# A change to a kernel

A Trainium2 kernel in Tile. Each change is traced through the code before it is run; then its result is given, and at the end why.

## The inputs

From the reference program:

~~~python
D_MODEL = 2048
BATCH = 1
SEQ = 256
DEPTH = 1
MIX_WIDTH = D_MODEL
SB_HEADS = 8
SB_HEAD_DIM = 128
SB_WIDTH = SB_HEADS * SB_HEAD_DIM
SB_BLOCK = 128
SSD_HEADS = 16
SSD_HEAD_DIM = 64
SSD_WIDTH = SSD_HEADS * SSD_HEAD_DIM
SSD_GROUPS = 2
SSD_STATE = 128
SSD_CONV = 4
SSD_CHUNK = 128
SSD_CONV_DIM = SSD_WIDTH + 2 * SSD_GROUPS * SSD_STATE
IN_PROJ_DIM = 3 * SB_WIDTH + SSD_WIDTH + SSD_CONV_DIM + SSD_HEADS
PEER_HEADS = 8
PEER_N_KEYS = 128
PEER_N_EXPERTS = PEER_N_KEYS * PEER_N_KEYS
PEER_KEY_DIM = 256
PEER_HALF = PEER_KEY_DIM // 2
PEER_TOPK = 16
PEER_TOKEN_BLOCK = 128
RMS_EPS = 1e-6
kernel_name = "hymba_sb_ssd_peer_block"
_drawn_inputs = setup_inputs
def setup_inputs(seed: int = 0) -> dict:
    key = jax.random.key(seed)
    ks = jax.random.split(key, 20)
    f32 = jnp.float32
    nrm = lambda k, shape, sc: jax.random.normal(k, shape, f32) * sc
    gain = lambda k, shape: 1.0 + 0.02 * jax.random.normal(k, shape, f32)
    dt0 = jnp.exp(jax.random.uniform(ks[8], (DEPTH, SSD_HEADS), f32, float(np.log(1e-3)), float(np.log(1e-1))))
    return {
        "x": jax.random.normal(ks[0], (BATCH, SEQ, D_MODEL), f32),
        "attn_norm": gain(ks[1], (DEPTH, D_MODEL)),
        "w_in": nrm(ks[2], (DEPTH, D_MODEL, IN_PROJ_DIM), D_MODEL ** -0.5),
        "sb_q_norm": gain(ks[3], (DEPTH, SB_HEAD_DIM)),
        "sb_k_norm": gain(ks[4], (DEPTH, SB_HEAD_DIM)),
        "conv_w": nrm(ks[5], (DEPTH, SSD_CONV, 1, SSD_CONV_DIM), SSD_CONV ** -0.5),
        "conv_b": nrm(ks[6], (DEPTH, SSD_CONV_DIM), 0.02),
        "dt_bias": jnp.log(jnp.expm1(dt0)),
        "a_log": jnp.log(jax.random.uniform(ks[9], (DEPTH, SSD_HEADS), f32, 1.0, 16.0)),
        "d_skip": gain(ks[10], (DEPTH, SSD_HEADS)),
        "sb_out_norm": gain(ks[11], (DEPTH, SB_WIDTH)),
        "ssd_out_norm": gain(ks[12], (DEPTH, SSD_WIDTH)),
        "w_out": nrm(ks[13], (DEPTH, MIX_WIDTH, D_MODEL), MIX_WIDTH ** -0.5),
        "ffn_norm": gain(ks[14], (DEPTH, D_MODEL)),
        "peer_query": nrm(ks[15], (DEPTH, D_MODEL, PEER_HEADS * PEER_KEY_DIM), D_MODEL ** -0.5),
        "peer_sub_keys": nrm(ks[16], (DEPTH, PEER_HEADS, 2, PEER_N_KEYS, PEER_HALF), PEER_HALF ** -0.5),
        "peer_down": nrm(ks[17], (DEPTH, PEER_N_EXPERTS, D_MODEL), D_MODEL ** -0.5),
        "peer_up": nrm(ks[18], (DEPTH, PEER_N_EXPERTS, D_MODEL), (PEER_HEADS * PEER_TOPK) ** -0.5),
    }
def setup_inputs(seed=0):
    import zlib
    import numpy as np
    out = dict(_drawn_inputs(seed))
    spreads = {}
    factors = {'attn_norm': 2.771,
     'sb_q_norm': 8.0,
     'sb_k_norm': 8.0,
     'conv_b': 4.12,
     'd_skip': 176.818,
     'sb_out_norm': 17.598,
     'ssd_out_norm': 16.497,
     'ffn_norm': 31.361}
    for name, (base, spread) in spreads.items():
        noise = np.random.default_rng([zlib.crc32(name.encode()), seed]).standard_normal(out[name].shape)
        drawn = base * np.exp(spread * noise) if base else spread * noise
        out[name] = __import__('jax').numpy.asarray(drawn.astype(out[name].dtype))
    for name, factor in factors.items():
        out[name] = (out[name] * factor).astype(out[name].dtype)
    return out
~~~

## The kernel

This version passes the check below. Parts that the changes do not touch are left out, as marked.

~~~python
from contextlib import ExitStack
import concourse.bass as bass
import concourse.tile as tile
from concourse import mybir
from concourse._compat import with_exitstack
F32 = mybir.dt.float32
F32R = mybir.dt.float32r
BF = mybir.dt.bfloat16
HF = mybir.dt.float16
I32 = mybir.dt.int32
U32 = mybir.dt.uint32
AF = mybir.ActivationFunctionType
OP = mybir.AluOpType
AX = mybir.AxisListType
PSUM = bass.MemoryType.PSUM
P = 128
T = 256
D = 2048
ND = D // P
H = 8
SH = 16
NK = 128
TOPK = 16
EPS = 1e-6
CAP = 80.0
NEG = -3.0e38
RUNS = [(a, TOPK // (a + 1)) for a in range(8)]
NCAND = sum(n for _, n in RUNS) + 8
C_ATTN = 0
C_FFN = 16
C_QN = 32
C_KN = 33
C_CW = 34
C_CB = C_CW + 48
C_SBO = C_CB + 12
C_SSO = C_SBO + 8
C_DSK = C_SSO + 8
NCOLS = C_DSK + 8
K_ID = 0
K_ONE = 128
K_NEG1 = 256
K_NT = 384
K_TU = 512
K_M = 640
K_MN = 1024
K_EPS = 1408
K_1 = 1409
K_I50 = 1410
K_ST = K_I50 + NCAND
NST = 64
K_MK = K_ST + NST
K_CP = K_MK + 3
K_BT = K_CP + 9 * P
K_HV = K_BT + 9 * P
K_LO = K_HV + P
NCONST = K_LO + 2
NE = NK * NK
NDN = 16
NSC = NK - NDN
SPC = (15, 15, 10, 10, 6, 6, 6, 6, 22)
CAPS = (17, 17, 12, 12, 7, 7, 7, 7, 25)
LC = len(CAPS) - 1
BASE = [sum(CAPS[:k]) for k in range(LC + 1)]
SIDES = (((0, 1), (2, 3)), ((0, 3), (2, 1)), ((0, 2), (1, 3)))
PHASE = (0, 0, 0, 0, 1, 1, 2, 2)
NTS = sum(CAPS)
NDT = SPC[0] + SPC[1]
NTH = sum(SPC[2:LC])
NTD = NTS - sum(SPC)
GENERAL = True
LOOK = 2
AHEAD = 5
LOOKT = 3
BUFD = (4, 6, 7)
LOOK2 = 1
G2T = 4
GX = 3
CR = 2.0
CLAG = 2
IR = 1.0
ILAG = 2
YR = 2
YC = 2
YT = 16
GR = 1.0
KP = 0
GW = 3
GLAG = 1
ZLAG = 4
OLAG = 7
TF = 10
XZ = 12
HU = 3
GU = 5
DU = 7
DN = 30
NE0 = 8
NPG = 4
YF = 3
HNP = 16
YP = 3
FR = (0.2, 0.35)
FLAG = 6
DLAG = 5
DLOOK = 4
RES0 = 14
NA = 4
TD = -3
HY = 1
FILL = (0,) * 16
PLP = 3
NCX = 2
NCY = 2
EV = 1
EF = (3, 1)
LP = 5
SDG = 5
XW = (1, 5)
XS = (4, 12)
XP = 0
CL = (1, 5, 16)
XQ = 3
SHA = 0.0
SHB = 0.0
SHC = 0.0
NRAW = 3
NHI = 3
NLO = 2
FIRST = 5
DSC = 5
PACE = ("dve", "pool", "act", "sp")
DKQ = 3
@with_exitstack
def tile_block(ctx: ExitStack, tc: tile.TileContext, xT, w_f, w_v, w_dt, w_o, w_q, sk, dnt, down, up,
               cols, hcols, cst, sel, sel2_, out):
    nc = tc.nc
    cp = ctx.enter_context(tc.tile_pool(name="cp", bufs=1))
    st = ctx.enter_context(tc.tile_pool(name="st", bufs=2))
    wk = ctx.enter_context(tc.tile_pool(name="wk", bufs=2))
    ps = ctx.enter_context(tc.tile_pool(name="ps", bufs=3, space=PSUM))
    dr = ctx.enter_context(tc.tile_pool(name="dr", bufs=1, space=bass.MemoryType.DRAM))
    def rot(name, tag, n, dt=F32):
        return cp.tile([P, n], dt, tag=tag, bufs=1, name=name)
    big = [rot(f"big{k}", f"b{k}", 4096) for k in range(4)]
    colt = rot("colt", "colt", NCOLS + 35)
    ident = rot("ident", "ident", P)
    misc = rot("misc", "misc", 2 + NCAND)
    iota = cp.tile([P, NK, G2T], BF, name="iota")
    gi = cp.tile([P, 5, T], BF, tag="gi", bufs=1, name="gi")
# ... lines 150 to 153 left out
    h_dram = dr.tile([P, ND, T], F32, name="h_dram")
    g_dram = dr.tile([NE + P, T], F32, name="g_dram")
    zd_dram = dr.tile([NDN * P, T], F32, name="zd_dram")
    hn_dram = dr.tile([P, 2 * ND * T], F32, name="hn_dram")
# ... lines 158 to 164 left out
    def slot(i, off=0, n=4096):
        return big[i][:, off:off + n]
    def oslot(i, off=0, n=4096):
        return odd[:, i * 4096 + off:i * 4096 + off + n]
    def w3(ap, b):
        return ap.rearrange("p (a b) -> p a b", b=b)
# ... lines 171 to 173 left out
    def ps_mm(name, shape=(P, T)):
        return ps.tile(list(shape), F32, tag="mm", bufs=3, name=name)
    def ps_at(name, shape=(P, T)):
        return ps.tile(list(shape), F32, tag="at", bufs=2, name=name)
    def ps_ms(name, shape=(P, T)):
        return ps.tile(list(shape), F32, tag="ms", bufs=3, name=name)
    def wtile(shape, name, dt=F32):
        return wk.tile(shape, dt, tag="w", bufs=6, name=name)
    def wide(name, shape=(P, 2 * T), dt=F32):
        return wk.tile(list(shape), dt, tag="v", bufs=2, name=name)
# ... lines 184 to 189 left out
    def raw_tile(name):
        return st.tile([P, 1024], F32, tag="raw", bufs=NRAW, name=f"raw_{name}")
    bufs = {"raw": NRAW, "hi": NHI, "lo": NLO}
    def split(raw, name, th="hi", tl="lo"):
        hi = st.tile([P, 1024], F32R, tag=th, bufs=bufs[th], name=f"hi_{name}")
        lo = st.tile([P, 1024], F32R, tag=tl, bufs=bufs[tl], name=f"lo_{name}")
        marks["act"] = nc.scalar.activation(hi, raw, AF.Copy).ins
        lo_count[0] += share[0]
        pool = lo_count[0] >= 1
        lo_count[0] -= pool
        eng = nc.gpsimd if pool else nc.vector
        marks["pool" if pool else "dve"] = eng.tensor_tensor(lo, raw, hi.bitcast(F32), op=OP.subtract).ins
        return hi, lo
    def load(src, name):
        raw = raw_tile(name)
        marks["sp"] = nc.sync.dma_start(raw, src).ins
        return split(raw, name)
    n_plain = [0]
    def load_plain(src, name, go):
        n = len(items)
        def get():
            tag = ("raw", "hi")[n_plain[0] % 2]
            n_plain[0] += 1
            raw = st.tile([P, 1024], F32, tag=tag, bufs=bufs[tag], name=f"raw_{name}")
            marks["sp"] = nc.sync.dma_start(raw, src).ins
            return raw
        fetches[n] = get
        items.append(((lambda: (fetched.pop(n),)), go))
    def mm_plain(acc, raw, mv, k):
        for j in range(8):
            marks["pe"] = nc.tensor.matmul(acc, raw[:, j * P:(j + 1) * P], mv[:, k * 8 + j, :], start=(k + j == 0), stop=(k * 8 + j == ND - 1)).ins
            if fine[0] and j in (1, 4, 6):
                work()
    def after(n, fn):
        due.append([n, fn])
    def tick():
        with ExitStack() as es:
            for k in PACE:
                if k in marks:
                    es.enter_context(tc.issue_after(marks[k]))
            work()
    def work():
        for g in list(bg):
            if next(g, "end") == "end":
                bg.remove(g)
        for e in list(due):
            e[0] -= 1
            if e[0] <= 0:
                due.remove(e)
                e[1]()
    def drain(g):
        for _ in g:
            pass
        if g in bg:
            bg.remove(g)
# ... lines 245 to 247 left out
    def stream(items, upto=None, only=None):
        n = len(items) if upto is None else upto
        i = stream.pos
        while i < n:
            for k in range(i, i + AHEAD):
                if k in fetches:
                    fetched[k] = fetches.pop(k)()
                elif k not in fetched and k not in loaded:
                    break
            for k in range(i, min(i + 1 + look[0], only or len(items))):
                if k not in loaded:
                    loaded[k] = items[k][0]()
            items[i][1](*loaded.pop(i))
            i += 1
            tick()
        stream.pos = i
# ... lines 264 to 266 left out
    def mm_half(acc, ah, al, hf, hi, lo, start, stop):
        for j in range(8):
            d = hf * 8 + j
            w = hi[:, j * P:(j + 1) * P]
            nc.tensor.matmul(acc, w, ah[:, d, :], start=(start and j == 0), stop=False)
            nc.tensor.matmul(acc, w, al[:, d, :], start=False, stop=False)
            if fine[0] and j % 4 == 3:
                work()
        for j in range(8):
            d = hf * 8 + j
            nc.tensor.matmul(acc, lo[:, j * P:(j + 1) * P], ah[:, d, :], start=False, stop=(stop and j == 7))
    def add_proj(src, get_h, name, done, order=(0, 1), get_acc=ps_mm, loader=None, keep=None):
        keep = {} if keep is None else keep
        for k in order:
            def go(hi, lo, k=k):
                if "acc" not in keep:
                    keep["acc"] = get_acc(name)
                    keep["n"] = 0
                ah, al = get_h()
                keep["n"] += 1
                mm_half(keep["acc"], ah, al, k, hi, lo, keep["n"] == 1, keep["n"] == 2)
                if keep["n"] == 2:
                    done(keep["acc"])
            if loader:
                items.append(((lambda k=k: loader(k)), go))
            else:
                items.append(((lambda k=k: load(src[:, k * 8:k * 8 + 8, :], f"{name}_{k}")), go))
        return keep
    def split_wide(dst_h, dst_l, src, eng):
        nc.scalar.activation(dst_h, src, AF.Copy)
        eng.tensor_tensor(dst_l, src, dst_h.bitcast(F32), op=OP.subtract)
    def split_gain(dst_h, dst_l, src, gain):
        nc.scalar.activation(dst_h, src, AF.Copy, scale=gain)
        nc.vector.scalar_tensor_tensor(dst_l, src, gain, dst_h.bitcast(F32), op0=OP.mult, op1=OP.subtract)
    def inv_rms(r, acc, n):
        nc.scalar.activation(r, acc, AF.Sqrt, bias=eps_c[0:r.shape[0]], scale=1.0 / n)
        nc.vector.reciprocal(r, r)
# ... lines 304 to 344 left out
    R = slice(0, SH)
    R3 = slice(0, 96)
    def parts3(dst, src):
        nc.vector.tensor_copy(dst[0:SH, :], src)
        nc.vector.tensor_tensor(t3f[R, :], src, dst[0:SH, :], op=OP.subtract)
        nc.vector.tensor_copy(t3[R, :], t3f[R, :])
        nc.vector.tensor_copy(dst[32:32 + SH, :], t3[R, :])
        nc.vector.tensor_tensor(t3f[R, :], t3f[R, :], t3[R, :], op=OP.subtract)
        nc.vector.tensor_copy(dst[64:64 + SH, :], t3f[R, :])
    def load_x(i):
        nc.sync.dma_start(xt[:, 2 * i:2 * i + 2, :], xT[:, 2 * i:2 * i + 2, :])
# ... lines 356 to 371 left out
    def x_stats():
        acc = ps_ms("xss")
        for q in range(4):
            nc.tensor.matmul(acc, ones, sqw[0][:, q * T:(q + 1) * T], start=(q == 0), stop=(q == 3))
        inv_rms(xinv, acc, D)
        nc.gpsimd.iota(oslot(1, 0, NK * G2T).bitcast(I32).rearrange("p (a b) -> p a b", b=G2T),
                       pattern=[[1, NK], [0, G2T]], base=0, channel_multiplier=0)
        nc.gpsimd.tensor_copy(iota.rearrange("p a b -> p (a b)"), oslot(1, 0, NK * G2T).bitcast(I32))
    def get_x():
        return xh, xl
    def xbc_done(f, acc):
        if f == 0:
            after(XQ, lambda: (x_stats(), xbc_evac(0, acc)))
        elif f == 1:
            after(XQ - 1, lambda: xbc_evac(1, acc))
        else:
            if f == 2:
                share[0] = SHA
            xbc_evac(f, acc)
    def xbc_evac(f, acc):
        xp = wide(f"xp{f}", (P, T + 3))
        nc.gpsimd.memset(xp[:, 0:3], 0.0)
        nc.vector.tensor_tensor(xp[:, 3:T + 3], acc, xinv, op=OP.mult)
        cv = wtile([P, T], f"cv{f}")
        cw = C_CW + 4 * f
        nc.scalar.activation(cv, xp[:, 3:T + 3], AF.Identity, bias=colt[:, C_CB + f:C_CB + f + 1], scale=colt[:, cw + 3:cw + 4])
        for j in range(3):
            nc.vector.scalar_tensor_tensor(cv, xp[:, j:j + T], colt[:, cw + j:cw + j + 1], cv, op0=OP.mult, op1=OP.add)
        nc.scalar.activation(xbc[:, f, :], cv, AF.Silu)
    for f in range(12):
        add_proj(w_f[16 + f], get_x, f"xb{f}", lambda acc, f=f: xbc_done(f, acc))
    def dt_load(k):
        raw = raw_tile(f"dt{k}")
        nc.gpsimd.memset(raw, 0.0)
        nc.scalar.dma_start(w3(raw, P)[:, :, 0:SH], w_dt[:, k * 8:k * 8 + 8, :])
        return split(raw, f"dt{k}")
# ... lines 408 to 527 left out
    def dt_done(acc):
        gens["ssd"] = ssd(acc)
        share[0] = SHB
        bg.append(gens["ssd"])
    add_proj(None, get_x, "dt", dt_done, loader=dt_load)
    def kq_sums(f0):
        j = f0 // 4
        for g in range(4):
            nc.tensor.matmul(gens["kqss"][32 * g:32 * g + 32, :], strip[:, 31 - j:63 - j], z_sb[:, (f0 + g) % 8, :],
                             start=(j == 0), stop=(j == 3), tile_position=(0, 32 * g))
    def kq_done(f, acc):
        if f == 0:
            gens["kqss"] = ps_ms("kqss")
        nc.vector.tensor_tensor(kq[:, f, :], acc, xinv, op=OP.mult)
        nc.scalar.activation(z_sb[:, f % 8, :], kq[:, f, :], AF.Square)
        if f % 4 == 3:
            after(DKQ, lambda: kq_sums(f - 3))
        if f == 15:
            gens["att"] = attention()
            bg.append(gens["att"])
    for f in range(16):
        add_proj(w_f[f], get_x, f"kq{f}", lambda acc, f=f: kq_done(f, acc))
    def attention():
        nc.vector.tensor_scalar(gq, colt[:, C_QN:C_QN + 1], colt[:, C_KN:C_KN + 1], P ** -0.5, op0=OP.mult, op1=OP.mult)
        for _ in range(DKQ + 1):
            yield
        while gens["ssd"] in bg:
            yield
        inv_rms(r16, gens["kqss"], P)
# ... lines 557 to 578 left out
        W = [w3(a, 384) for a in aw]
        A = [w3(a, 384) for a in ab_]
        def qn(h):
            bc = ps_at(f"qb{h}")
            nc.tensor.matmul(bc, sel2[:, h * P:(h + 1) * P], r163, start=True, stop=True)
            nc.vector.scalar_tensor_tensor(kq[:, 8 + h, :], kq[:, 8 + h, :], gq, bc, op0=OP.mult, op1=OP.mult)
        def logits(h):
            lg = ps_at(f"lg{h}", (P, 384))
            nc.tensor.matmul(lg[:, 0:T], kq[:, h, 0:P], kq[:, 8 + h, :], start=True, stop=True)
            nc.tensor.matmul(lg[:, T:384], kq[:, h, P:T], kq[:, 8 + h, P:T], start=True, stop=True)
            w = W[h // 4][:, h % 4, :]
            nc.vector.scalar_tensor_tensor(w[:, 0:T], lg[:, 0:T], invk[:, h:h + 1], mn_c[:, 0:T], op0=OP.mult, op1=OP.add)
            nc.vector.scalar_tensor_tensor(w[:, T:384], lg[:, T:384], invk[:, 16 + h:17 + h], mn_c[:, 0:P], op0=OP.mult, op1=OP.add)
        def keep_logs(g):
            nc.scalar.activation(ab_[g], aw[g], AF.Abs)
            nc.scalar.activation(ab_[g], ab_[g], AF.Exp, scale=-1.0)
            nc.scalar.activation(ab_[g], ab_[g], AF.Ln, bias=one_c)
            nc.vector.scalar_tensor_tensor(ab_[g], aw[g], 0.0, ab_[g], op0=OP.max, op1=OP.add)
        def later(h):
            w = W[h // 4][:, h % 4, :]
            a = A[h // 4][:, h % 4, :]
            l2 = ps_at(f"lt{h}", (P, 384))
            nc.tensor.matmul(l2, nt_c, a, start=True, stop=False)
            nc.tensor.matmul(l2[:, P:T], neg1, a[:, T:384], start=False, stop=True)
            nc.vector.tensor_tensor(w, w, l2, op=OP.add)
        def weigh(h):
            w = W[h // 4][:, h % 4, :]
            oo = ps_ms(f"oo{h}")
            nc.tensor.matmul(oo, v_sb[:, 0, h * P:(h + 1) * P], w[:, 0:T], start=True, stop=False)
            nc.tensor.matmul(oo[:, P:T], v_sb[:, 1, h * P:(h + 1) * P], w[:, T:384], start=False, stop=True)
            nc.vector.tensor_copy(oT[:, h, :], oo)
# ... lines 610 to 629 left out
        for h in range(0, H, 2):
            while f"v{h // 4}" not in gens:
                yield
            weigh(h)
# ... lines 634 to 638 left out
    def v_item(cc, d2):
        def go(hi, lo):
            if d2 == 0:
                gens["va"] = [ps_mm(f"v{cc}{tt}", (P, 512)) for tt in range(2)]
            va = gens["va"]
            for tt in range(2):
                for part, mv in ((xh, hi), (xl, hi), (xh, lo)):
                    for j in range(2):
                        d = 2 * d2 + j
                        nc.tensor.matmul(va[tt], part[:, d, tt * P:(tt + 1) * P], mv[:, j * 512:(j + 1) * 512],
                                         start=(d2 == 0 and j == 0 and part is xh and mv is hi),
                                         stop=(d == ND - 1 and mv is lo))
            if d2 == 7:
                for tt in range(2):
                    nc.scalar.activation(v_sb[:, tt, cc * 512:(cc + 1) * 512], va[tt], AF.Copy, scale=xcol[:, tt:tt + 1])
                gens[f"v{cc}"] = True
        items.append((lambda: load(w_v[cc, :, 2 * d2:2 * d2 + 2, :], f"v{cc}{d2}"), go))
    for cc in range(2):
        for d2 in range(8):
            v_item(cc, d2)
    def z_done(f, acc):
        if f == 0:
            gens["mhl"] = None
        nc.vector.tensor_tensor(z_sb[:, f, :], acc, xinv, op=OP.mult)
        nc.scalar.activation(z_sb[:, f, :], z_sb[:, f, :], AF.Silu)
        nc.vector.tensor_tensor(yT[:, f, :], yT[:, f, :], z_sb[:, f, :], op=OP.mult)
        g = f // 4
        if f % 4 == 0:
            gens[f"s{g}"] = mix(yT, range(4 * g, 4 * g + 4), C_SSO, 8, f"s{g}")
        next(gens[f"s{g}"])
        if f % 4 == 3:
            bg.append(gens[f"s{g}"])
    def mhl():
        if gens.get("mhl") is None:
            gens["mhl"] = rot("mhl", "hn", 8192, F32R)
        return gens["mhl"]
# ... lines 675 to 705 left out
    for f in range(8):
        add_proj(w_f[28 + f], get_x, f"z{f}", lambda acc, f=f: z_done(f, acc))
    def get_mix():
        return w3(mhl()[:, 0:4096], T), w3(mhl()[:, 4096:8192], T)
    def hg():
        if "hg" not in gens:
            gens["hg"] = rot("hg", "lo", 8192)
        return w3(gens["hg"][:, 0:4096], T)
# ... lines 714 to 733 left out
    for d in range(FIRST):
        add_proj(w_o[d], get_mix, f"wo{d}", lambda acc, d=d: wo_done(d, acc), order=(1,), keep=firsts[d])
    for d in range(FIRST, ND):
        add_proj(w_o[d], get_mix, f"wo{d}", lambda acc, d=d: wo_done(d, acc))
    def rest(n):
        for _ in range(n):
            yield
# ... lines 741 to 780 left out
    def q_done(hc, acc):
# ... lines 782 to 786 left out
        def scores():
# ... lines 788 to 799 left out
            if hc % 4 == 3 or hc == 13:
# ... lines 801 to 804 left out
                if hc == 15:
                    bg.append(listing())
        after(DSC, scores)
    def get_hn():
        return w3(gens["hnl"][:, 0:4096], T), w3(gens["hnl"][:, 4096:8192], T)
    def dn_done(i, acc):
        ge = wtile([P, T], f"ge{i}")
        nc.scalar.activation(ge, acc, AF.Gelu)
        after(SDG, lambda: nc.sync.dma_start(zd_dram[i * P:(i + 1) * P, :], ge))
    def dense(i):
        keep = {}
        for k in range(2):
            def go(raw, k=k):
                if k == 0:
                    keep["acc"] = ps_mm(f"dn{i}")
                mm_plain(keep["acc"], raw, xt, k)
                if k:
                    dn_done(i, keep["acc"])
            load_plain(dnt[i][:, k * 8:k * 8 + 8, :], f"dn{i}_{k}", go)
    def query(hc):
        keep = {}
        for k in range(2):
            def go(raw, k=k):
                if k == 0:
                    keep["acc"] = ps_mm(f"pq{hc}")
                mm_plain(keep["acc"], raw, hg(), k)
                if k:
                    q_done(hc, keep["acc"])
            load_plain(w_q[hc][:, k * 8:k * 8 + 8, :], f"pq{hc}_{k}", go)
    n_fill = 0
    for hc in range(16):
# ... lines 836 to 841 left out
        def pairs(v):
            v = v.rearrange("p t (h c) k -> p t h c k", c=2)
            return v[:, :, hs, 0, :], v[:, :, hs, 1, :]
        def heads(v):
            return v.rearrange("p (t h) k -> p t h k", t=2)[:, :, hs, :]
# ... lines 847 to 856 left out
        def both(v):
            return v.rearrange("p (t h) k -> p t h k", t=2)[:, :, h, :]
# ... lines 859 to 891 left out
    def bfs(o, n):
        return s1[:, o:o + n * NK // 2].bitcast(BF).rearrange("p (a b) -> p a b", b=NK)
# ... lines 894 to 904 left out
    idx_t = cp.tile([P, 2 * NTS + NTD + 1], I32, name="idx")
# ... lines 906 to 909 left out
    TT, TS = nc.vector.tensor_tensor, nc.vector.tensor_scalar
    def list_consts():
        nc.gpsimd.tensor_copy(iota_c, iota50.unsqueeze(2).to_broadcast([P, NCAND, TOPK]))
        nc.gpsimd.dma_start(s1[:, 0:1152].bitcast(BF), cst[:, K_CP:K_HV])
        nc.gpsimd.dma_start(s1[:, 1152:1280].bitcast(BF), cst[:, K_M:K_M + 2 * P])
        nc.gpsimd.dma_start(s1[:, 1280:1344].bitcast(BF), cst[:, K_HV:K_LO])
        nc.gpsimd.dma_start(lop, cst[:, K_LO:K_LO + 2])
    def at(v, n=NK):
        return v.unsqueeze(1).to_broadcast([P, n, G2T])
    def counts(cnt):
# ... lines 920 to 923 left out
        while t0 < T or q:
            credit += CR
            while q and q[0][0] <= step - CLAG:
                _, t, B, O = q.pop(0)
                for k in range(G2T):
                    nc.tensor.matmul(cnt[:, t // 64, :], B[:, :, k], O[:, :, k], start=(t % 64 + k == 0), stop=(t % 64 + k == 63))
            while t0 < T and credit >= 1 and len(q) < 5:
                credit -= 1
                if (t0 // G2T) % 3 == 2:
                    w = wide(f"cBO{t0}", (P, 2, NK, G2T), BF)
                    B, O = w[:, 0], w[:, 1]
                else:
                    B, O = wtile([P, NK, G2T], f"cB{t0}", BF), wtile([P, NK, G2T], f"cO{t0}", BF)
# ... lines 937 to 1077 left out
    def inverse(ip):
# ... lines 1079 to 1082 left out
        while c0 < NK or q:
            credit += IR
            while q and q[0][0] <= step - ILAG:
                _, c, B, A, A2 = q.pop(0)
                for k in range(G2T):
                    nc.tensor.matmul(ip, B[:, :, k], A[:, 1, :, k], start=(c + k == 0), stop=False)
                    nc.tensor.matmul(ip, B[:, :, k], A2[:, :, k], start=False, stop=(c + k == NK - 1))
            while c0 < NK and credit >= 1 and len(q) < 2:
                credit -= 1
                cs = slice(c0, c0 + G2T)
                B = wtile([P, NK, G2T], f"iB{c0}", BF)
                A2 = wtile([P, NTS, G2T], f"iA{c0}", BF)
                A = wide(f"iA{c0}", (P, 2, NTS, G2T), BF)
# ... lines 1096 to 1104 left out
    def gates():
        def onehots(t0):
            ts_ = slice(t0, t0 + G2T)
            B = wtile([P, NK, G2T], f"B_{t0}", BF)
            O = wtile([P, NK, G2T], f"O_{t0}", BF)
            A = wide(f"A_{t0}", (P, 2, NK, G2T), HF)
            TT(B, iota, at(i2T[:, ts_]), op=OP.is_equal)
            TT(O, iota, at(i1T[:, ts_]), op=OP.is_equal)
            nc.gpsimd.tensor_tensor(B, B, at(pT[:, ts_]), op=OP.mult)
            TT(A, O.unsqueeze(1).to_broadcast([P, 2, NK, G2T]), gT[:, :, ts_].unsqueeze(2).to_broadcast([P, 2, NK, G2T]), op=OP.mult)
            return t0, B, A
        def products(t0, B, A):
# ... lines 1117 to 1123 left out
            if o == P - G2T:
                h = t0 // P
                def put(c):
                    cs = slice(16 * c, 16 * c + 16)
                    nc.sync.dma_start(g_dram[0:NE].rearrange("(i p) t -> p i t", p=P)[:, cs, h * P:(h + 1) * P],
                                        gbuf[c // 2][:, c % 2 * 16:c % 2 * 16 + 16, :])
                gens["put"] = [lambda c=c: put(c) for c in (4, 5, 6, 7, 0, 1, 2, 3)]
                gens["last"] = h
        credit = 0.0
        q = []
        t0 = 0
        while t0 < T or q:
            if gens.get("put"):
                gens["put"].pop(0)()
                yield from rest(GW if t0 < T else GX)
                continue
            credit += GR
            while q and (len(q) > GLAG or t0 == T):
                products(*q.pop(0))
            while t0 < T and credit >= 1:
                credit -= 1
                q.append(onehots(t0))
                t0 += G2T
            yield
        while gens.get("put"):
            gens["put"].pop(0)()
            yield from rest(GX)
    def gated(n):
        while not gens.get("last") or len(gens["put"]) > n:
            work()
    def prepare():
        z = wtile([P, T], "zrow")
        nc.gpsimd.memset(z, 0.0)
        nc.gpsimd.dma_start(g_dram[NE:NE + P, :], z)
        for k in range(HNP):
            yield from rest(YP)
            c = slice(8192 // HNP * k, 8192 // HNP * (k + 1))
            nc.sync.dma_start(hn_dram[:, c], gens["hnl"][:, c].bitcast(F32))
# ... lines 1162 to 1168 left out
    def mixed(*runs):
        return [j for _, j in sorted(((i + 0.5 + 0.01 * r) / len(run), j) for r, run in enumerate(runs) for i, j in enumerate(run))]
# ... lines 1171 to 1193 left out
    def regions():
        lo_t = rot("raws", "lo", 8192)
        ring.extend(lo_t[:, 2048 * k:2048 * (k + 1)] for k in range(4))
    def pump(most=99):
        while most and pos[0] < len(gathers):
            what, j = gathers[pos[0]]
            if not ring:
                return
            where[what, j] = ring.pop(0)
            pos[0] += 1
            most -= 1
# ... lines 1205 to 1209 left out
    def row(what, j):
        return where[what, j]
    def release(what, j):
        ring.append(where.pop((what, j)))
        pump()
    def zh(n, w=P):
        if n < 4:
            return part["xa"][:, 3584 + P * n:3584 + P * n + w]
        if n < XZ:
            return part["zr"][:, P * (n - 4):P * (n - 4) + w]
        n -= XZ
        if n == 0:
            gated(2)
        if n < 32:
            return held("zh", "b0")[:, P * n:P * n + w]
        return held("zh2", "b1")[:, P * (n - 32):P * (n - 32) + w]
    def held(name, tag, dt=F32):
        if name not in part:
            part[name] = rot(name, tag, 4096, dt)
        return part[name]
    def zc(r):
        if r < 16:
            return held("zc", "xb")[:, T * r:T * (r + 1)]
        return part["xa"][:, 2048 + T * (r - 16):2048 + T * (r - 15)]
    def zd(j):
        n = dn_of[j]
        o = max(NTH - XZ - 32, 0) * P + sum(T if kind[i] == LC else P for i, m in dn_of.items() if m < n)
        return held("zh2", "b1")[:, o:o + (T if kind[j] == LC else P)]
    def hbuf():
        return held("hb", "b1", F32R).rearrange("p (x d t) -> p x d t", x=2, d=ND)
    def keep_tokens(k, c):
        a, b = SIDES[PHASE[k]][k % 2]
        ds = slice(4 * c, 4 * c + 4)
        for p in range(2):
            dst_ = hbuf()[:, p, ds, :].rearrange("p d (q t) -> p d q t", q=2)
            src = get_hn()[p][:, ds, :].rearrange("p d (q t) -> p d q t", q=4)[:, :, a:b + 1:b - a, :]
            if KP:
                nc.gpsimd.tensor_copy(dst_, src)
            else:
                nc.scalar.activation(dst_, src, AF.Copy)
    def hnt(p):
        gated(6 - 2 * p)
        return held(f"hnt{p}", f"b{p + 2}", F32R)
    def dcol(k, n=1):
        if "dsc" not in gens:
            gens["dsc"] = cp.tile([P, 8 * NDT + 128], F32, tag="gi", bufs=1, name="dsc")
        return gens["dsc"][:, NDT * k:NDT * (k + n)]
    def fetch_gate(dst, j, w):
        nc.gpsimd.indirect_dma_start(out=dst, out_offset=None, in_=g_half if w == P else g_dram,
                                     in_offset=bass.IndirectOffsetOnAxis(ap=idx[:, 1, j:j + 1], axis=0))
    pgs = []
    forming = []
    def pg_slot():
        while not pgs:
            forming.pop(0)[1]()
        return pgs.pop(0)
    def halves(k, v):
        a, b = SIDES[PHASE[k]][k % 2]
        return v[:, 64 * a:64 * a + 64], v[:, 64 * b:64 * b + 64]
    tcount = [0]
    def turned(tp, name, mark=False):
        tcount[0] += 1
        tag = ("hi", "lo", "hi")[tcount[0] % 3]
        w = st.tile([P, 1024], F32R, tag=tag, bufs=bufs[tag], name=name)
        hi, lo = w[:, 0:512], w[:, 512:1024]
        a = nc.scalar.activation(hi, tp, AF.Copy).ins
        d = nc.vector.tensor_tensor(lo, tp, hi.bitcast(F32), op=OP.subtract).ins
        if mark and "hnt" in gens:
            marks["act"], marks["dve"] = a, d
        return hi, lo
    zbank = []
    def unit_t(k, r):
        keep = {}
        j = BASE[k] + r
        a, b = sorted(SIDES[PHASE[k]][k % 2])
        def tokens(p, d):
            if b - a > 1:
                return hbuf()[:, p, d, :]
            return get_hn()[p][:, d, 64 * a:64 * a + P]
        def pre(s):
            tp = ps_mm(f"tp{j}_{s}", (P, 512))
            for dd in range(2):
                d = 2 * s + dd
                for i in range(2):
                    nc.tensor.transpose(tp[:, (2 * dd + i) * P:(2 * dd + i + 1) * P], row("down", j + i)[:, d * P:(d + 1) * P], ident)
            if s == 7:
                for i in range(2):
                    release("down", j + i)
            return turned(tp, f"t{j}_{s}", True)
        def go(hi, lo, s):
            if s == 0:
                if len(zbank) < DU:
                    zbank.append(ps_ms(f"z{j}", (P, 512)))
                else:
                    zbank.append(zbank[-2])
                keep["z"] = zbank[-1]
            z = keep["z"][:, 0:T]
            for dd in range(2):
                d = 2 * s + dd
                wh, wl = hi[:, dd * T:(dd + 1) * T], lo[:, dd * T:(dd + 1) * T]
                nc.tensor.matmul(z, tokens(0, d), wh, start=(d == 0), stop=False)
                nc.tensor.matmul(z, tokens(0, d), wl, start=False, stop=False)
                nc.tensor.matmul(z, tokens(1, d), wh, start=False, stop=(d == ND - 1))
            if s % 2 and last_b.get((k, r)) is not None:
                gated(0)
                with tc.issue_after(marks["act"]):
                    keep_tokens(last_b[k, r], s // 2)
            if s == 7 and (k, r) == ts_[TD][1:]:
                formed.extend(sorted(dn_of, key=lambda j: PHASE[kind[j]] if kind[j] < LC else 1))
            if s == 7:
                zt = wtile([P, T], f"zt{j}")
                nc.scalar.activation(zt, z, AF.Gelu)
                def back():
                    zT = keep["z"][:, T:2 * T]
                    for i in range(2):
                        nc.tensor.transpose(zT[:, i * P:(i + 1) * P], zt[:, i * P:(i + 1) * P], ident)
                    dst_ = zh(th_of[j], T)
                    a_, b_ = SIDES[PHASE[k]][k % 2]
                    if a_ < b_:
                        nc.scalar.activation(dst_, zT, AF.Copy)
                    else:
                        v, s_ = [x.rearrange("p (i h t) -> p i h t", i=2, h=2) for x in (dst_, zT)]
                        for h in range(2):
                            nc.scalar.activation(v[:, :, h, :], s_[:, :, 1 - h, :], AF.Copy)
                    formed.append(j)
                    formed.append(j + 1)
                after(ZLAG, back)
        return [((lambda s=s: pre(s)), (lambda hi, lo, s=s: go(hi, lo, s))) for s in range(8)]
    formed = []
    def unit_c(r):
        keep = {}
        def pre(s):
            tp = ps_mm(f"tc{r}_{s}", (P, 512))
            for dd in range(4):
                d = 4 * s + dd
                nc.tensor.transpose(tp[:, dd * P:(dd + 1) * P], row("down", BASE[LC] + r)[:, d * P:(d + 1) * P], ident)
            if s == 3:
                release("down", BASE[LC] + r)
            return turned(tp, f"c{r}_{s}")
        def go(hi, lo, s):
            if s == 0 and r == 0:
                part["xa"] = rot("xa2", "xa", 4096)
                ring.append(part["xa"][:, 0:2048])
                pump()
            if s == 0:
                keep["z"] = ps_ms(f"zc{r}")
            z = keep["z"]
            ah, al = get_hn()
            for dd in range(4):
                d = 4 * s + dd
                wh, wl = hi[:, dd * P:(dd + 1) * P], lo[:, dd * P:(dd + 1) * P]
                nc.tensor.matmul(z, wh, ah[:, d, :], start=(d == 0), stop=False)
                nc.tensor.matmul(z, wh, al[:, d, :], start=False, stop=False)
                nc.tensor.matmul(z, wl, ah[:, d, :], start=False, stop=(d == ND - 1))
            if s == 3:
                nc.scalar.activation(zc(r), z, AF.Gelu)
                formed.append(BASE[LC] + r)
        return [((lambda s=s: pre(s)), (lambda hi, lo, s=s: go(hi, lo, s))) for s in range(4)]
    d_list = sorted(d_of, key=d_of.get)
    prepped = [0]
    def d_prep(n):
        j = d_list[n]
        if n % 4 == 0:
            gens["otv"] = wide(f"ot{n}", (P, 4, P), F32R)
        o = gens["otv"][:, n % 4, :]
        gens[f"ot{n}"] = o
        pg = pg_slot()
        dcol(0)
        fetch_gate(pg[:, 0:P], j, P)
        def find():
            TS(pg[:, P:T], pg[:, 0:P], 0.0, None, op0=OP.is_gt)
            nc.vector.tensor_reduce(dcol(0)[:, n:n + 1], pg[:, 0:P], axis=AX.X, op=OP.add)
            nc.vector.scalar_tensor_tensor(pg[:, 0:P], pg[:, P:T], 1.0, iota[:, :, 0], op0=OP.mult, op1=OP.mult, accum_out=dcol(7)[:, n:n + 1])
            after(OLAG, turn_)
        def turn_():
            if "otb" not in gens:
                gens["otb"] = ps_ms("otb", (P, 512))
            ot = gens["otb"][:, n % 4 * P:(n % 4 + 1) * P]
            nc.tensor.transpose(ot, pg[:, P:T], ident)
            nc.scalar.activation(o, ot, AF.Copy)
            pgs.append(pg)
        after(DLAG, find)
        prepped[0] = n + 1
    def xbank():
        if "xb" not in gens:
            gens["xb"] = [ps_at(f"xt{k}", (P, 512)) for k in range(2)]
        gens["xb"].append(gens["xb"].pop(0))
        return gens["xb"][-1]
    def begin():
        while due:
            work()
        gens["oa"] = [[mk(f"out{tt}{dc}", (P, 512)) for dc, mk in enumerate(mks)]
                      for tt, mks in enumerate(((ps_mm, ps_ms, ps_ms, ps_ms), (ps_mm, ps_mm, ps_at, ps_at)))]
        stage[0] = 1
        marks.pop("pool", None)
        kept = held("zh2", "b1")[:, 3072:4096]
        nc.scalar.activation(kept, part["zr"], AF.Copy)
        part["zr"] = kept
        gens["x3"] = st.tile([P, 1024], F32R, tag="raw", bufs=NRAW, name="x3")
        v = rot("rows_hn", "hn", 8192)
        ring.extend(v[:, 2048 * k:2048 * (k + 1)] for k in range(4))
        pump()
    def unit_d(k, r):
        j = BASE[k] + r
        n = d_of[j]
        def pre(c):
            xe = xbank()
            for p in range(2):
                nc.tensor.matmul(xe, gens[f"ot{n}"], hnt(p)[:, 2048 * k + 512 * c:2048 * k + 512 * (c + 1)],
                                 start=(p == 0), stop=(p == 1))
            return (xe,)
        def go(xe, c):
            rw = row("down", j)[:, c * 512:(c + 1) * 512]
            nc.vector.scalar_tensor_tensor(rw, rw, 1.0, xe, op0=OP.mult, op1=OP.mult, accum_out=dcol(3, 4)[:, 4 * n + c:4 * n + c + 1])
            if c == 0 and n + DLOOK < NDT:
                d_prep(n + DLOOK)
            if c == 3:
                release("down", j)
                if n == NDT - 1:
                    sums()
                if n % 4 == 3 or n == NDT - 1:
                    m = n // 4 * 4
                    ms = slice(m, n + 1)
                    dga, dz, dsv = [dcol(k) for k in range(3)]
                    nc.vector.tensor_reduce(dz[:, ms], dcol(3, 4)[:, 4 * m:4 * n + 4].rearrange("p (n c) -> p n c", c=4), axis=AX.X, op=OP.add)
                    nc.scalar.activation(dz[:, ms], dz[:, ms], AF.Gelu)
                    TT(dsv[:, ms], dz[:, ms], dga[:, ms], op=OP.mult)
        return [((lambda c=c: pre(c)), (lambda xe, c=c: go(xe, c))) for c in range(4)]
    def turn_hn():
        for p in range(2):
            for tt in range(2):
                for c in range(4):
                    tp = ps_at(f"hnt{p}{tt}{c}", (P, 512))
                    for i in range(4):
                        d = 4 * c + i
                        o = 4096 * p + d * T + tt * P
                        nc.tensor.transpose(tp[:, i * P:(i + 1) * P], gens["hnl"][:, o:o + P].bitcast(F32), ident)
                    o = 2048 * tt + 512 * c
                    nc.scalar.activation(hnt(p)[:, o:o + 512], tp, AF.Copy)
                    yield
    multiplied = set()
    stage = [0]
    def fetch_form(j):
# ... lines 1453 to 1461 left out
        def multiply():
            if not sparse[j]:
                z = zd(j)
                if k < 4:
                    TT(z, pg[:, 0:P], zr[:, k % 2 * P:k % 2 * P + P], op=OP.mult)
                elif k < LC:
                    for h, (g, v) in enumerate(zip(halves(k, pg), halves(k, zr))):
                        TT(z[:, 64 * h:64 * h + 64], g, v, op=OP.mult)
                else:
                    TT(z, pg, zr, op=OP.mult)
                pgs.append(zr)
            elif k < 4:
                TT(zh(th_of[j]), zh(th_of[j]), pg[:, 0:P], op=OP.mult)
            elif k < LC:
                z = zh(th_of[j])
                for h, g in enumerate(halves(k, pg)):
                    TT(z[:, 64 * h:64 * h + 64], z[:, 64 * h:64 * h + 64], g, op=OP.mult)
            else:
                z = zc(j - BASE[LC])
                TT(z, z, pg, op=OP.mult)
            pgs.append(pg)
            multiplied.add(j)
        return multiply
    def form():
        done_ = 0
        credit = 0.0
        step = 0
        while done_ < NTH + SPC[LC] + NTD or forming:
            step += 1
            while forming and forming[0][0] <= step - FLAG:
                forming.pop(0)[1]()
            if formed:
                credit = min(credit + FR[stage[0]], 2.0)
                j = min(formed, key=order.index)
                if credit >= 1 and len(pgs) >= (1 if sparse[j] else 2):
                    credit -= 1
                    formed.remove(j)
                    forming.append((step, fetch_form(j)))
                    done_ += 1
            yield
    for _, k, r in cs_:
        items.extend(unit_c(r))
        gathers.append(("down", BASE[k] + r))
    t_mark = len(items)
    u_mark = []
    dus = [unit_d(k, r) for _, k, r in ds_]
    left = list(range(DN))
    for i, (_, k, r) in enumerate(ts_):
        u_mark.append(len(items))
        u = unit_t(k, r)
        gathers += [("down", BASE[k] + r + x) for x in range(2)]
        more = 2 if (i - DU) * (DN - len(ts_) + DU) % (len(ts_) - DU) < DN - len(ts_) + DU else 1
        for x in range(more if i >= DU else 0):
            n = left.pop(0)
            gathers.append(("down", d_list[n]))
            u[8 * x:8 * x + 4] = [v for p in zip(u[8 * x:8 * x + 4], dus[n]) for v in p]
        items.extend(u)
    d_mark = len(items)
    runs = [list(range(BASE[k], BASE[k] + CAPS[k])) for k in range(LC + 1)]
    ncs = (CAPS[LC] - NCX - NCY, NCX, NCY)
    order = []
    phase = []
    for f in range(3):
        c = runs[LC][sum(ncs[:f]):sum(ncs[:f + 1])]
        own = [[j for j in runs[k] if j not in order] for k in range(LC) if PHASE[k] == f]
        if f < 2:
            order += [c[0], *mixed(*own, c[1:-1]), c[-1]]
        else:
            order += [c[0], *mixed(own[0], own[1][:-3], c[1:]), *own[1][-3:]]
        phase += [f] * (len(order) - len(phase))
    on = [(0, 1) if kind[j] == LC else (kind[j] % 2,) for j in order]
    pieces = [(n, hf) for n in range(NTS) for hf in range(2)]
    for f in range(3):
        b = len(phase) - phase[::-1].index(f)
        a = b - (2 if f < 2 else 3)
        pieces[2 * a:2 * b] = [(n, hf) for hf in range(2) for n in range(a, b)]
    ends = {}
    starts = {}
    for i, (n, hf) in enumerate(pieces):
        for tt in on[n]:
            ends[phase[n], tt, hf] = i
            starts.setdefault((phase[n], tt, hf), i)
    pw = {}
    spent = []
    halves_of = {}
    def plain(n):
        return order[n] in runs[2][:NE0]
    def split_p(n):
        if n >= NTS or n in pw:
            return
        j = order[n]
        k = kind[j]
        f = phase[n]
        if k < 2 and sparse[j]:
            ph = wtile([P, T], f"p{n}", F32R)[:, 0:P]
            TS(ph, iota[:, :, 0], dcol(7)[:, d_of[j]:d_of[j] + 1], None, op0=OP.is_equal)
            pw[n] = (ph, None)
            return
        while j not in multiplied:
            work()
        src = zd(j) if not sparse[j] else zh(th_of[j]) if k < LC else zc(j - BASE[LC])
        if plain(n):
# ... lines 1564 to 1585 left out
    def p_cuts(src, k, f):
        if f == 0:
            return [(slice(0, T), src)]
        cuts = []
        for o, (a, b) in enumerate(SIDES[f] if k == LC else SIDES[f][k % 2:k % 2 + 1]):
            o *= P
            if a < b:
                cuts.append((slice(o, o + P), w3(src, 64)[:, a:b + 1:b - a, :]))
            else:
                cuts += [(slice(o, o + 64), src[:, 64 * a:64 * a + 64]), (slice(o + 64, o + P), src[:, 64 * b:64 * b + 64])]
        return cuts
    def used_up(j):
        halves_of[j] = halves_of.get(j, 0) + 1
        if halves_of[j] == 2:
            spent.append(j)
    def up_load(i):
# ... lines 1602 to 1608 left out
        hi = st.tile([P, 1024], F32R, tag=th, bufs=bufs[th], name=f"hi_up{n}_{hf}")
        lo = st.tile([P, 1024], F32R, tag=tl, bufs=bufs[tl], name=f"lo_up{n}_{hf}") if tl else gens["x3"]
# ... lines 1611 to 1618 left out
    def sums():
        gens["ob"] = [rot(f"ob{k}", f"b{2 + k}", 4096) for k in range(2)]
        for k in range(4):
            nc.sync.dma_start(htv()[:, 4 * k:4 * k + 4, :], h_dram[:, 4 * k:4 * k + 4, :])
    def htv():
        return w3(gens["ob"][1], T)
    def residual(tt, c):
        for d in range(4 * c, 4 * c + 4):
            nc.tensor.matmul(gens["oa"][tt][c][:, (d % 4) * P:(d % 4 + 1) * P], htv()[:, d, tt * P:(tt + 1) * P], ident,
                             start=False, stop=False)
    def obuf(tt, dc, n=1, k=1):
        o = (tt * 4 + dc) * 512
        return gens["ob"][k][:, o:o + n * 512]
# ... lines 1632 to 1654 left out
    def up_go(i, hi, lo):
        n, hf = pieces[i]
        oa = gens["oa"]
        while spent:
            release("up", spent.pop(0))
        for m, _ in pieces[i + 1:i + 1 + LP]:
            split_p(m)
# ... lines 1662 to 1676 left out
        if f < 2:
            if i == max(ends[f, tt, hf] for tt in range(2)):
                after(EV, lambda: turn(f, hf))
        else:
            for tt in range(2):
                if i == ends[f, tt, hf]:
                    for c in range(2):
                        after(EF[tt], lambda tt=tt, dc=2 * hf + c: finish(tt, dc))
    def finish(tt, dc):
        o = obuf(tt, dc)
        nc.vector.tensor_tensor(o, gens["oa"][tt][dc], o, op=OP.add)
        store(tt, dc)
    ups = [((lambda i=i: up_load(i)), (lambda hi, lo, i=i: up_go(i, hi, lo))) for i in range(2 * NTS)]
    items.extend(ups)
    gathers.extend(("up", order[n]) for n in dict.fromkeys(n for n, _ in pieces))
    def store(tt, dc):
        for k, q in enumerate(SIDES[-1][tt]):
            (nc.scalar if k else nc.sync).dma_start(out[64 * q:64 * q + 64, dc * 512:(dc + 1) * 512], obuf(tt, dc)[64 * k:64 * k + 64])
    def rest_tile(i):
# ... lines 1696 to 1705 left out
        for c0 in range(0, NK, G2T):
            B = wide(f"rest_B{c0}", (P, NK, G2T), BF)
# ... lines 1708 to 1772 left out
    for d in range(ND):
        for k in range(2):
            if d == XS[k]:
                loaded[k] = split(first[k], f"first{k}")
        gain = colt[:, C_ATTN + d:C_ATTN + d + 1]
        if d >= ND - XP:
            xg = wtile([P, T], f"xg{d}")
            nc.gpsimd.tensor_scalar(xg, xt[:, d, :], gain, None, op0=OP.mult)
            nc.gpsimd.tensor_copy(xh[:, d, :], xg)
            nc.gpsimd.tensor_tensor(xl[:, d, :], xg, xh[:, d, :].bitcast(F32), op=OP.subtract)
        else:
            split_gain(xh[:, d, :], xl[:, d, :], xt[:, d, :], gain)
    def squares():
        for q in range(4):
            xq = xt_t[:, 1024 * q:1024 * (q + 1)]
            nc.scalar.activation(sqw[q], xq, AF.Square)
            if q:
                nc.vector.tensor_tensor(sqw[0], sqw[0], sqw[q], op=OP.add)
            if q > 1:
                yield
    bg.append(squares())
    for k, n in enumerate(CL):
        after(n, lambda k=k: load_consts(k))
    stream(items, wo_mark)
    drain(gens["att"])
    drain(gens["s0"])
    stream(items, wo_mid)
    drain(gens["s1"])
    stream(items, s1_mark)
    bg.append(prepare())
    stream(items, s1_end - LOOK)
    while "listed" not in gens:
        work()
    look[0] = LOOKT
    part["zr"] = raw_tile("zr")
    stream(items, u_mark[HU])
    pg_all = [t[:, T * k:T * (k + 1)] for t in [raw_tile(f"small{k}") for k in range(2)] for k in range(4)]
    gens["hnt"] = turn_hn()
    bg.append(gens["hnt"])
    stream(items, u_mark[GU])
    while gens["hnt"] in bg:
        work()
    pgs.extend(pg_all[:NPG])
    gens["form"] = form()
    bg.append(gens["form"])
    for n in range(DLOOK):
        after(1 + 6 * n, lambda n=n: d_prep(n))
    stream(items, d_mark, d_mark)
    pgs.extend(pg_all[NPG:])
    begin()
    look[0] = LOOK2
    stream(items)
    while due:
        work()
    if GENERAL:
        part["rest"] = [rot(f"rest_{t}", t, 4096, dt) for t, dt in (("b0", F32), ("b1", F32), ("xa", F32R), ("xb", F32R), ("b2", F32))]
        n_rest = nc.values_load(nr_i[0:1, 0:1], min_val=0, max_val=NK)
        with tc.For_i(0, n_rest, 1) as i:
            rest_tile(i)
def _layout(x, attn_norm, w_in, sb_q_norm, sb_k_norm, conv_w, conv_b, dt_bias, a_log, d_skip,
            sb_out_norm, ssd_out_norm, w_out, ffn_norm, peer_query, peer_sub_keys, peer_down, peer_up):
    import numpy as np
    a = {k: np.asarray(v) for k, v in locals().items() if k != "np"}
    def tiles(w):
        return w.reshape(ND, P, -1, P).transpose(2, 1, 0, 3)
    def col(v):
        return v.reshape(-1, P).T
    w = a["w_in"][0]
    z0, b0, t0 = 3072, 4096, 5632
    r = {}
    r["xT"] = a["x"][0].reshape(T, ND, P).transpose(2, 1, 0)
    r["w_f"] = np.concatenate([tiles(w[:, 1024:2048]), tiles(w[:, 0:1024]), tiles(w[:, b0:t0]), tiles(w[:, z0:b0])])
    r["w_v"] = w[:, 2048:3072].reshape(ND, P, 2, 512).transpose(2, 1, 0, 3)
    r["w_dt"] = w[:, t0:].reshape(ND, P, SH).transpose(1, 0, 2)
    r["w_o"] = tiles(a["w_out"][0])
    r["w_q"] = tiles(a["peer_query"][0])
    r["sk"] = a["peer_sub_keys"][0].reshape(16, NK, P).transpose(2, 0, 1)
    r["down"] = a["peer_down"][0].reshape(NK, NK, D)
    r["dnt"] = a["peer_down"][0].reshape(NK, NK, ND, P)[NSC:].transpose(0, 3, 2, 1)
    r["up"] = a["peer_up"][0].reshape(NK, NK, D)
    cw = a["conv_w"][0][:, 0, :].reshape(4, 12, P).transpose(2, 1, 0).reshape(P, 48)
    r["cols"] = np.concatenate([col(a["attn_norm"][0]), col(a["ffn_norm"][0]), col(a["sb_q_norm"][0]), col(a["sb_k_norm"][0]),
                                cw, col(a["conv_b"][0]), col(a["sb_out_norm"][0]), col(a["ssd_out_norm"][0]),
                                col(np.repeat(a["d_skip"][0], 64))], axis=1)
    r["hcols"] = np.stack([a["dt_bias"][0], a["a_log"][0]], axis=1)
    one = np.ones((P, P), np.float32)
    strict = np.triu(one, 1)
    c = np.zeros((P, NCONST), np.float32)
    c[:, K_ID:K_ID + P] = np.eye(P, dtype=np.float32)
    c[:, K_ONE:K_ONE + P] = 1.0
    c[:, K_NEG1:K_NEG1 + P] = -1.0
    c[:, K_NT:K_NT + P] = -np.tril(one)
    c[:, K_TU:K_TU + P] = np.triu(one)
# ... lines 1866 to 1890 left out
def kernel(**inputs):
    import concourse.bacc as bacc
    from concourse.bass_utils import run_bass_kernel_spmd
    arrays = _layout(**inputs)
    nc = bacc.Bacc("TRN2", target_bir_lowering=False, num_devices=1)
    args = {k: nc.dram_tensor(f"in_{k}", v.shape, F32, kind="ExternalInput").ap() for k, v in arrays.items()}
    o = nc.dram_tensor("out_0", (T, D), F32, kind="ExternalOutput").ap()
    with tile.TileContext(nc) as tc:
        tile_block(tc, out=o, **args)
    res = run_bass_kernel_spmd(nc, [{f"in_{k}": v for k, v in arrays.items()}], core_ids=[0])
    return res.results[0]["out_0"].reshape(1, T, D)
~~~

## The check

Each version is built for the chip and then run in the instruction-level simulator with its race detector on. The run must end, and the outputs must be finite and agree with the reference within bounds. A version can fail by a data race, a semaphore race, a deadlock, NaN or inf, wrong values, a read of memory that it has not written, or a refusal by the build. The simulator fills memory that was never written with NaN and refuses most reads of bytes that still belong to an earlier tile. Tile gives a tile its slot at its first write; tiles of one tag take their slots in the order in which the code first writes them, while other ready work may be reordered; a deadlock over slots is found when the kernel is built. The race detector takes semaphore waits and drains, with what follows from them, as order. Queue order serves between TensorE's matmuls and transposes, except in the row-tile case below; on another engine it does not order a compute instruction's write after an earlier compute instruction's read, whatever the distance. It also counts as data races, when nothing orders them, two engines on one PSUM bank and 32-partition quadrant, reads included; two matmuls from different row tiles of one tiling mode into one bank and quadrant; and two Pool instructions in which different Q7 cores both read or both write the same 16 partitions, the cores being counted from each operand's start partition. A wait on an engine's compute instruction covers its earlier compute instructions. Most reads of SBUF or PSUM bytes last written under another tensor's name are refused, padding included.

## Change 1, to the kernel above

~~~diff
--- before.py
+++ after.py
@@ -87,7 +87,7 @@
 GW = 3
 GLAG = 1
 ZLAG = 4
-OLAG = 7
+OLAG = 5
 TF = 10
 XZ = 12
 HU = 3
@@ -99,7 +99,7 @@
 YF = 3
 HNP = 16
 YP = 3
-FR = (0.2, 0.35)
+FR = (0.3, 0.35)
 FLAG = 6
 DLAG = 5
 DLOOK = 4
@@ -1396,6 +1396,7 @@
         gens["xb"].append(gens["xb"].pop(0))
         return gens["xb"][-1]
     def begin():
+        settle_owed()
         while due:
             work()
         gens["oa"] = [[mk(f"out{tt}{dc}", (P, 512)) for dc, mk in enumerate(mks)]
@@ -1506,6 +1507,17 @@
     u_mark = []
     dus = [unit_d(k, r) for _, k, r in ds_]
     left = list(range(DN))
+    owed = []
+    def settle_owed():
+        while owed:
+            owed.pop(0)()
+    def joint(t, v):
+        def go(hi, lo):
+            t[1](hi, lo)
+            settle_owed()
+            r = v[0]()
+            owed.append(lambda: v[1](*r))
+        return t[0], go
     for i, (_, k, r) in enumerate(ts_):
         u_mark.append(len(items))
         u = unit_t(k, r)
@@ -1514,7 +1526,7 @@
         for x in range(more if i >= DU else 0):
             n = left.pop(0)
             gathers.append(("down", d_list[n]))
-            u[8 * x:8 * x + 4] = [v for p in zip(u[8 * x:8 * x + 4], dus[n]) for v in p]
+            u[4 * x:4 * x + 4] = [joint(t, v) for t, v in zip(u[4 * x:4 * x + 4], dus[n])]
         items.extend(u)
     d_mark = len(items)
     runs = [list(range(BASE[k], BASE[k] + CAPS[k])) for k in range(LC + 1)]
@@ -1816,7 +1828,7 @@
     gens["form"] = form()
     bg.append(gens["form"])
     for n in range(DLOOK):
-        after(1 + 6 * n, lambda n=n: d_prep(n))
+        after(1 + 4 * n, lambda n=n: d_prep(n))
     stream(items, d_mark, d_mark)
     pgs.extend(pg_all[NPG:])
     begin()
~~~

### Trace

**Step 1. Hunks.**
- `OLAG` 7 → 5: work calls between `find` and `turn_`. Touches `pg`, `otb` (PSUM tag "ms") and `otv` (tag "v").
- `FR[0]` 0.2 → 0.3: rate at which `form()` takes `pgs` slots before `begin()`.
- `begin()` calls `settle_owed()` first.
- New `owed`, `settle_owed`, `joint`: a token item's `go`, then the previously owed d `go`, then the d `pre` (matmul into an "at" bank); its own `go` is queued.
- Slice `u[8*x:8*x+4]` with interleaving → `u[4*x:4*x+4]` with joint items.
- `d_prep` start spacing 6 → 4.

**Step 2. Item counts and signatures.** `unit_t` returns 8 items. Sparse pairs: SPC[2:8] sums to 44, so 22 units if `ts_` lists them in pairs (as `unit_t` rows `j + i` suggest). With DU=7, `more` tests `(i-7)*15 % 15 < 15`, always 2. 15 units × 2 = 30 = DN, so `left` empties exactly. x=0 covers u[0:4] and x=1 covers u[4:8], with no growth in between, so the old stride of 8 is rightly 4. `pre` of unit_t returns `(hi, lo)`, which matches `go(hi, lo)`; `v[0]()` returns `(xe,)` and `v[1](*r)` takes it. `r` and `v` belong to each call. `begin` resolves `settle_owed` in the same enclosing function, and runs after its definition. Closed.

**Step 3. Does a second `pre` overwrite an `xe` not yet consumed?** Joint 0 writes bank A and owes go0. Joint 1 runs the token go, settles go0 (DVE reads A), writes B and owes go1. Joint 2 settles go1 and then writes A. At most one is owed. The two "at" tiles alternate in `xbank`, and Tile orders the A rewrite behind the DVE read. The token accumulator `z` is on an "ms" bank, so `start=(p == 0)` on `xe` clears no bits of it: the Trainium skill's page on PSUM limits that clear to the output's own bank. Closed by `gens["xb"].append(gens["xb"].pop(0))`.

**Step 4. Is `ot{n}` written before its matmul?** A d unit now takes 4 ticks instead of 8. Steady state: c=0 of n is in item a; its `go`, hence `d_prep(n+4)`, runs in item a+1; `pre(n+4)` runs in item a+16. The ticks after a+1 to a+15 give 15 work calls. `find` fires on the 5th and `turn_` on the 10th (an entry appended during a pass is not in that `list(due)`). 10 < 15, so the activation into `o` is traced first.
Start: preps at works 1, 5, 9, 13 from `u_mark[5]`; `turn_` at 11, 15, 19, 23. d0..d3 are multiplied in items 16, 20, 24, 28, each after as many works. d4: prepared in item 17, turned at work 27, used at item 32. No unwritten read.

**Step 5. `pg` slots.** NPG = 4. A d holds its `pg` for 10 works and preps come every 4, so at a prep two others are held (at work 13: preps 5 and 9; in item 17: preps 9 and 13). If `pgs` is then empty, the other two are in `forming`, so `forming.pop(0)` finds an entry. The early pop only moves `multiply` forward; its fetch is already traced. `form` takes nothing unless `len(pgs)` suffices. With the new FR, pressure rises (6 × 0.3 ≈ 2 entries), but starving merely delays forming. Closed by `while not pgs: forming.pop(0)[1]()`.

**Step 6. Tag "ms" order.** Three slots. z4 is done at about work 3 of this stream (ZLAG 4). z5 is first written in item 0, z6 in item 8, `otb` at work 11 (formerly 13). The order z5, z6, `otb` stays, with `otb` taking z4's slot. From unit 7 `zbank[-2]` reuses z5 and z6 in turn, 16 ticks apart, and `back` comes 4 ticks after each end. Closed.

**Step 7. `otv` on tag "v" (2 slots).** Group g+2 is first written by `turn_` of d 4g+8, prepared at go c=0 of 4g+4, hence after every matmul of group g. No wait cycle.

**Step 8. Row ring: can `row("down", j)` miss?** Delayed d releases hold a row one item longer. Take 5 slots as printed (4 from `regions`, one from `xa`). After the settle in u[0]: A, B, D1, D2, A'. Item 4 runs `pre(7)` through the lookahead of 3: A and B leave, B' and D1' enter. The go of item 4 releases D1, so D2' enters. Item 5 runs the first `pre` of the next unit and needs A' and B': present. The next u[0] releases D2, and A'' enters. The transition from unit 6 gives A7, B7, D0, D1, A8 at its `pre(7)`: the same state. Whether the unseen lines add slots is not shown, but more would only help.

**Step 9. `hi`/`lo` slots under denser token items.** Four consecutive `turned` tiles are live. The tag pattern hi, lo, hi gives at most 3 hi and 2 lo, equal to NHI and NLO. So the `act` and `dve` marks that later work queues behind never need a slot held by that work. Closed.

**Step 10. The tail.** The last joint leaves go c=3 of d29 owed. `begin()` settles it before any `oa` tile: it reads `xe`, releases the row, and runs `sums()`, whose `ob` tiles take b2 and b3 after the last `hnt` matmul. The reduction over m=28..29, Gelu and `dsv` follow inside it. The two `oa` tiles on "at" are then first written after `xb`'s last reads. `while due` finishes the `back` calls. No owed entry is lost.

**Step 11. FR and fewer ticks: `zh2` against `hb` on b1.** Dense rows enter `formed` only at s=7 of `ts_[-3]`; the first `zh2` write comes FLAG = 6 steps after `form()` takes the first of them, which may still be during the last two units. If either of the last two units read `hbuf`, that would collide. The order of `ts_` is left out. The guard is event-based, not tick-based: the rows are appended only after that unit's matmuls, at any rate. What the last two units use cannot be shown here. By rough count, about 36 entries form before that point against about 44 earlier, so the change does not obviously advance it. The remainder is formed later: `while j not in multiplied: work()` waits for each entry, and `begin()` keeps `zr` in a copy that `zh` looks up at call time.

**Step 12. Nested `work`.** `settle_owed` runs in `go` and in `begin`, never inside a generator or a `due` callback, so `d_prep` from there disturbs no running list.

**Step 13. Weighing.** No certain fault was found. The riskiest new access is the matmul on `gens[f"ot{n}"]` with only 15 works of lead, closed by DLAG + OLAG = 10. Second is the row ring, closed by the release in `pre(7)` before the next unit's first `pre`. The residue is the unseen order of `ts_` against `zh2`. The forecast is a pass.

Verdict before the run: it passes the check (chance of passing: 83 in 100).

### Result

The version passed the check. It also gave the right result on a Trainium2 chip.

## Why change 1 passed

A near version read memory that it had not written, or went out of bounds:

~~~text
RuntimeError: Attempt to read data for sbuf tensor ot0_10918 (id: 1177) accessed memory that's potentially conflicting with
  - A_248_9871 (line 183, id: 1111)
~~~

From that version to this one:

~~~diff
--- before.py
+++ after.py
@@ -88,5 +88,5 @@
 GLAG = 1
 ZLAG = 4
-OLAG = 7
+OLAG = 5
 TF = 10
 XZ = 12
@@ -100,5 +100,5 @@
 HNP = 16
 YP = 3
-FR = (0.2, 0.35)
+FR = (0.3, 0.35)
 FLAG = 6
 DLAG = 5
@@ -1829,5 +1829,5 @@
     bg.append(gens["form"])
     for n in range(DLOOK):
-        after(1 + 6 * n, lambda n=n: d_prep(n))
+        after(1 + 4 * n, lambda n=n: d_prep(n))
     stream(items, d_mark, d_mark)
     pgs.extend(pg_all[NPG:])
~~~

The easiest break is the start of the d units, whose one-hots come from `after(1 + 4 * n, lambda n=n: d_prep(n))` rather than from `d_prep(n + DLOOK)`. With joint items a d unit lasts 4 items, so d0 to d3 are multiplied in items 16, 20, 24 and 28 after `u_mark[GU]`, each after that many works. `turn_` writes `o` at work 1 + 4n + DLAG + OLAG = 11, 15, 19, 23: five works early each time. Later preps lead by 15 works and need 10.

The near version has spacing 6 and OLAG 7, so `turn_` falls at 13, 19, 25, 31. d2 is a work late and d3 three. `ot0` holds the slices of d0 to d3 in one tag "v" tile. d0 and d1 had written theirs, so the first matmul on `gens["ot2"]` reads bytes still owned by an `A_248` tile of `gates`. The message names the tiles; that d2's slice is meant is likely, from this count.

By the same count spacing 4 with OLAG 7 gives 13, 17, 21, 25 and would do, while OLAG 5 with spacing 6 leaves d3 at 29, one late (both not run). The rule, from the check and the message: a slice must be written in traced order before it is read; Tile adds no wait for a write traced later.

The trace in hindsight. The forecast was right. Step 4 decided it: its works 11, 15, 19, 23 against items 16, 20, 24, 28, and 10 against 15 in steady state, recount correctly, as do d4's items 17 and 32 and work 27. It gave the five-work lead that the near version lacks for d2 and d3. Step 2 took the pairing in `ts_` as likely, step 8 the five row slots as printed, and step 11 left open whether `zh2` meets `hbuf` on b1, since `ts_` is left out. The pass settles that doubt in the simulator for this input, and the right result agrees on the chip.

To carry over. When interleaved work is packed into fewer items, recount each delayed producer in `work()` calls against the item of its first consumer, for the start-up instances separately from the steady state, since their spacing is its own constant.
